# A change to a kernel

A Trainium2 kernel in raw Bass. Each change is traced through the code before it is run; then its result is given, and at the end why.

## The inputs

From the reference program:

~~~python
D_MODEL = 1024
BATCH = 1
SEQ = 512
DEPTH = 2
N_META = 16
ROPE_THETA = 500000.0
EPS = 1e-6
Q_BLOCK = 128
CHUNK = 128
NEG = -1e30
MLA_HEADS = 8
MLA_NOPE = 64
MLA_ROPE = 32
MLA_QK = MLA_NOPE + MLA_ROPE
MLA_V = 64
MLA_Q_RANK = 384
MLA_KV_RANK = 256
SSD_HEADS = 8
SSD_HEAD_DIM = 64
SSD_INNER = SSD_HEADS * SSD_HEAD_DIM
SSD_GROUPS = 2
SSD_STATE = 64
SSD_CONV = 5
SSD_CONV_CH = SSD_INNER + 2 * SSD_GROUPS * SSD_STATE
DIFF_HEADS = 4
DIFF_QK = 64
DIFF_V = 2 * DIFF_QK
DIFF_ROPE = DIFF_QK // 4
MLSTM_HEADS = 4
MLSTM_QK = 64
MLSTM_V = 128
D_MIX = MLA_HEADS * MLA_V + SSD_INNER + DIFF_HEADS * DIFF_V + MLSTM_HEADS * MLSTM_V
D_FF = -(-8 * D_MODEL // (3 * 256)) * 256
IN_COLS = sum(IN_SPLITS)
kernel_name = 'hybrid_mla_ssd_diff_mlstm_encoder'
~~~

The reference program's inputs, by name, type and shape:

~~~text
x: float32 [1, 512, 1024]
meta_tokens: float32 [16, 1024]
attn_norm_g: float32 [2, 1024]
w_in: float32 [2, 1024, 5056]
mla_q_norm_g: float32 [2, 384]
mla_kv_norm_g: float32 [2, 256]
mla_w_uq: float32 [2, 384, 768]
mla_w_ukv: float32 [2, 256, 1024]
mla_q_head_g: float32 [2, 96]
mla_k_head_g: float32 [2, 96]
mla_out_g: float32 [2, 512]
ssd_conv_w: float32 [2, 5, 768]
ssd_conv_b: float32 [2, 768]
ssd_dt_bias: float32 [2, 2, 8]
ssd_a_log: float32 [2, 2, 8]
ssd_d: float32 [2, 8]
ssd_norm_g: float32 [2, 512]
diff_q_head_g: float32 [2, 64]
diff_k_head_g: float32 [2, 64]
diff_lambda: float32 [2, 4, 64]
diff_out_g: float32 [2, 128]
mlstm_i_bias: float32 [2, 2, 4]
mlstm_f_bias: float32 [2, 2, 4]
mlstm_out_g: float32 [2, 128]
w_out: float32 [2, 2048, 1024]
ffn_norm_g: float32 [2, 1024]
w_ffn_in: float32 [2, 1024, 5632]
w_ffn_out: float32 [2, 2816, 1024]
~~~

## The kernel

This version passes the check below. Parts that the changes do not touch are left out, as marked.

~~~python
from contextlib import ExitStack
import numpy as np
import concourse.bass as bass
from concourse import mybir
FP32 = mybir.dt.float32
FP32R = mybir.dt.float32r
ALU = mybir.AluOpType
ACT = mybir.ActivationFunctionType
AX = mybir.AxisListType
DEPTH, D_MODEL, N_META, SEQ = 2, 1024, 16, 512
EPS, NEG = 1e-6, -1e30
P = 128
T = N_META + SEQ
HALF = T // 2
KD = D_MODEL // P
TILES = [(i * P, min(P, T - i * P)) for i in range(-(-T // P))]
NT = len(TILES)
# ... lines 18 to 23 stand in the diff
ML_H, ML_QK, ML_V = 4, 64, 128
D_FF = 2816
KF = D_FF // P
KM = 16
XS, BM, CM, MISC, ZT, MO, DQ, DK, MQ, MK, MV, CQ, CKV, DV = 0, 4, 5, 6, 7, 11, 15, 19, 23, 25, 27, 31, 34, 36
N_IN = 40
G_SSD, G_ML = 15, 31
SLOT = KD * P
S_OUT1, S_OUT2 = N_IN, N_IN + KD
# ... lines 33 to 35 left out
RAW = 2
PARTS = 2
N_RAW = N_SLOT + 1
UQ_HEADS = 3
G_OUT1, G_OUT2, G_FIN, G_FOUT = N_IN, N_IN + KD, N_IN + 2 * KD, N_IN + 2 * KD + 2 * KF
N_GROUP = G_FOUT + KD
# ... lines 42 to 45 left out
NDEC = 2 * SSD_H + 2 * ML_H
C_ML, C_DT, C_NM = 2 * SSD_H, NDEC, NDEC + 2 * SSD_H
NCOL = C_NM + 2 * ML_H
def layout(fields):
    at, out = 0, {}
    for name, n in fields:
# ... lines 52 to 58 stand in the diff
                         ("conv_w", 6 * TAPS), ("conv_b", 6), ("ssd_g", 4), ("ssd_d", SSD_H), ("dq_g", 1), ("dk_g", 1),
                         ("diff_out_g", 1), ("ml_out_g", 1), ("bias", 1), ("a_log", 1), ("i_bias", 1), ("lam", 4 * DIFF_QK),
                         ("lambda_init", 2)])
STEPS_SSD, STEPS_ML, STEPS = 2 * SSD_H * NT, 2 * ML_H * NT, 2 * (SSD_H + ML_H) * NT
N_ATT_M = MLA_H * NT
N_ATT = N_ATT_M + 2 * DIFF_H * NT
SQ_D, SQ_S, SQ_C, SQ_M = 0, 8, 12, 17
N_SQ = SQ_M + 2 * MLA_H
RS_A, RS_D, RS_S, RS_C, RS_M, RS_F = 0, 1, 9, 10, 12, 12 + 2 * MLA_H
N_RS = RS_F + 1
JOB_UNITS = {4: (SQ_C, 3, RS_C), 6: (SQ_C + 3, 2, RS_C + 1)}
# ... lines 70 to 72 left out
        self.sem, self.per = sem, per
    def at(self, layer, k):
        return layer * self.per + k
def trunk(nc, x_t, w_stream, w_heads, params, consts, out):
    ctx = ExitStack()
    with ctx:
        def sb(name, shape, dtype=FP32):
# ... lines 80 to 82 left out
        def signal(name, per):
            return Signal(ctx.enter_context(nc.semaphore(name)), per)
        h = sb("h", [P, KD, T])
        proj_at = nc.sbuf_base
        proj = sb("proj", [P, N_IN * T])
        proj_r = overlaid("proj_r", [P, N_IN * T], FP32R, proj_at)
        mix = sb("mix", [P, KM * T], FP32R)
        raw = sb("raw", [P, RAW, SLOT])
        parts_at = nc.sbuf_base
        parts = sb("parts", [P, PARTS, 2, SLOT], FP32R)
        w_head = overlaid("w_head", [P, 4, SLOT], FP32, parts_at)
# ... lines 94 to 98 left out
        rstd = sb("rstd", [P, T])
# ... lines 100 to 102 left out
        qh = sb("qh", [P, 2, WIDE])
        kh = sb("kh", [P, 2, T])
# ... lines 105 to 108 left out
        con = sb("con", [P, N_CONST])
# ... lines 110 to 124 left out
        pb = ctx.enter_context(nc.psum_tensor("pb", [P, 8, 512], FP32))
        def C(name, rows_=slice(0, P)):
            return con[rows_, CONST[name][0]:CONST[name][1]]
# ... lines 128 to 130 left out
        def tile_of(buf, k, a=0, b=T, rows_=slice(0, P)):
            return buf[rows_, k * T + a:k * T + b]
        def halves(ap):
            return ap.rearrange("p (a b) -> p a b", b=HALF)
        def pair(p, rows_=slice(0, P)):
            return pb[rows_, 2 * p:2 * p + 2, 0:HALF]
# ... lines 137 to 155 left out
        def mixed_parts(k):
            return tile_of(mix, k), tile_of(proj_r, MIXED[k])
        def act_parts(k):
            lead = tile_of(proj_r, k if k < DQ else k + KM)
# ... lines 160 to 163 left out
        def mask(d, j):
# ... lines 165 to 171 left out
            v = u - 2 * SSD_H
            return v // 2, v % 2, 2 * SSD_H + (v % 2) * ML_H + v // 2
# ... lines 174 to 201 stand in the diff
        def bank_pair(g):
            if G_SSD <= g < G_ML:
# ... lines 204 to 211 left out
        const_in = signal("const_in", 0)
        table_in = signal("table_in", 0)
# ... lines 214 to 216 left out
        cleared = signal("cleared", 0)
        loaded = [signal(f"loaded{s}", 0) for s in range(RAW)]
        head_in = [signal(f"head_in{s}", 1) for s in range(4)]
        lead_ready = signal("lead_ready", N_SLOT)
        split = signal("split", N_SLOT)
        mixed_lead = signal("mixed_lead", KD + 4)
        mixed = signal("mixed", KM)
        w_used = signal("w_used", N_SLOT)
        evac = signal("evac", N_GROUP)
# ... lines 226 to 230 left out
        sq_used = signal("sq_used", N_SQ)
        rs_ready = signal("rs_ready", N_RS)
        rs_used = signal("rs_used", 8 + 1 + 2 + 2 * MLA_H)
# ... lines 234 to 240 left out
        rows_ready = signal("rows_ready", 1)
        rows_split = signal("rows_split", 2)
# ... lines 243 to 250 stand in the diff
        tr_evac = signal("tr_evac", 7 * NT)
        cb_ps = signal("cb_ps", 2 * NT)
# ... lines 253 to 267 left out
        p_ps = signal("p_ps", 2 * MLA_H)
# ... lines 269 to 284 left out
        act_chain = signal("act_chain", 0)
        block = ctx.enter_context(nc.Block())
        @block.sync
        def _(sp):
            for k in range(KD):
# ... lines 290 to 305 stand in the diff
                    for c in range(4):
                        sp.dma_start(w_head[:, c, :], w_heads[4 * l + c, :, :]).then_inc(head_in[c].sem, 16)
            for k in range(KD):
                sp.wait_ge(evac.sem, evac.at(DEPTH - 1, G_FOUT + k + 1))
                sp.dma_start(out[:, k, :], h[:, k, N_META:T]).then_inc(stored.sem, 16)
            sp.wait_ge(stored.sem, 16 * KD)
        @block.gpsimd
        def _(pool):
            nc.gpsimd.memset(v_tok[:, :], 0.0).then_inc(cleared.sem, 1)
            nc.gpsimd.memset(mbuf[:, :, :], 0.0).then_inc(cleared.sem, 1)
# ... lines 316 to 322 stand in the diff
                pool.wait_ge(lead_ready.sem, n + 1)
                nc.gpsimd.tensor_tensor(parts[:, n % PARTS, 1, :], w, parts[:, n % PARTS, 0, :].bitcast(FP32),
                                        ALU.subtract).then_inc(split.sem, 1)
            def mixed_split(l, k):
                lead, other = mixed_parts(k)
                nc.gpsimd.tensor_copy(lead, tile_of(proj, MIXED[k])).then_inc(mixed_lead.sem, 1)
                pool.wait_ge(mixed_lead.sem, mixed_lead.at(l, k + 1))
                nc.gpsimd.tensor_tensor(other, tile_of(proj, MIXED[k]), lead.bitcast(FP32), ALU.subtract).then_inc(mixed.sem, 1)
            for l in range(DEPTH):
                for s in range(N_SLOT):
                    rest(l, s)
# ... lines 334 to 345 stand in the diff
                    if MO + 1 <= s < MO + 5:
                        f = s - MO - 1
                        pool.wait_ge(o_tanh.sem, o_tanh.at(l, f + 1))
                        nc.gpsimd.tensor_scalar(tile_of(proj, MO + f), tile_of(proj, MO + f), 0.5, 0.5,
                                                ALU.mult, ALU.add).then_inc(o_sig.sem, 1)
                    if s == N_IN - 1:
                        pool.wait_ge(w_used.sem, w_used.at(l, N_IN))
                        pool.wait_ge(rs_used.sem, rs_used.at(l, 9))
# ... lines 354 to 360 left out
                        nc.gpsimd.tensor_tensor(tile_of(proj, DQ + t), tile_of(proj, DQ + t), C("cos_d"),
                                                ALU.mult).then_inc(qcos.sem, 1)
        @block.tensor
        def _(pe):
            def product(p, lhs_t, rhs, start, stop, rows_=slice(0, P)):
                for a in range(2):
                    last = nc.tensor.matmul(pb[rows_, 2 * p + a, 0:HALF], lhs_t, rhs[:, a * HALF:(a + 1) * HALF],
                                            start=start, stop=stop)
                return last
# ... lines 370 to 375 left out
                product(0, C("ones"), rstd2, True, True).then_inc(res_sum.sem, 1)
# ... lines 377 to 396 left out
            def beside(l, g, j, operand, chunks):
                if chunks[j][0] == 0 and chunks[j][1] > 0:
                    pe.wait_ge(evac.sem, evac.at(l, g))
                split_product(l, g, *chunks[j], operand)
# ... lines 401 to 410 left out
            def out_transposes(l, idx, src, i):
                b = 4 + idx % 2
                pe.wait_ge(tr_evac.sem, tr_evac.at(l, max(idx - 1, 0)))
                for f in range(4):
                    last = src(b, f, i)
                last.then_inc(tr_ready.sem, 1)
# ... lines 417 to 419 left out
                    return nc.tensor.transpose(pb[0:w, b, f * P:(f + 1) * P], tile_of(proj, tile0 + f, a, a + w), C("ident"))
                return one
            def to_features(buf):
                def one(b, f, i):
                    w = TILES[i][1]
# ... lines 425 to 432 stand in the diff
                        for k in range(KD):
# ... lines 434 to 444 stand in the diff
                    nc.tensor.matmul(o, kh[0:NDEC, 1, a:a + w], C("lin_i", slice(0, NDEC)), start=False, stop=False)
                    last = nc.tensor.matmul(o, mbuf[0:NDEC, 1, a:a + w], C("lin_sp", slice(0, NDEC)), start=False, stop=True)
                last.then_inc(cols_ps.sem, 1)
# ... lines 448 to 460 left out
                for u in range(2 * SSD_H):
                    hd, d, _ = unit(u)
                    if d == 0:
                        pe.wait_ge(y_evac.sem, y_evac.at(l, max(hd - 1, 0)))
                    for j, (_, kw) in enumerate(TILES):
# ... lines 466 to 469 left out
                        for i in blocks:
                            last = nc.tensor.matmul(pb[:, 6 + hd % 2, i * SSD_P:(i + 1) * SSD_P],
# ... lines 472 to 482 left out
                            product(1, C("perm_d"), tile_of(proj, DQ + u - 4), True, True).then_inc(rot_ready.sem, 1)
# ... lines 484 to 511 left out
                for n in range(STEPS_ML):
# ... lines 513 to 521 left out
                    for i in (range(j, NT) if d == 0 else range(j + 1)):
                        first = (j == 0 and i in (0, 3)) if d == 0 else (i, j) in ((0, 0), (3, 3))
                        c = (i % 3) * (ML_V + 1)
                        last = nc.tensor.matmul(pb[:, 4 + i // 3, c:c + ML_V + 1],
# ... lines 526 to 539 left out
                pe.wait_ge(loaded[n_uv % RAW].sem, 16 * (n_uv // RAW + 1))
                w_uv = raw[:, n_uv % RAW, :]
                pe.wait_ge(nd_evac.sem, nd_evac.at(l, 2 * ML_H))
                pe.wait_ge(rs_used.sem, rs_used.at(l, 11))
                def v_product(i):
                    a, wd = TILES[i]
                    pe.wait_ge(v_ready.sem, v_ready.at(l, max(i - 1, 0)))
                    for c in range(2):
                        last = nc.tensor.matmul(pb[0:wd, 4 + i % 2, 0:512], tile_of(proj, CKV + c, a, a + wd),
# ... lines 549 to 579 stand in the diff
                    if n < N_ATT_M and i == 0:
                        pe.wait_ge(roped.sem, roped.at(l, 8 + 2 * hd + 2))
                    product(n % 2, q, k, True, True).then_inc(s_ps.sem, 1)
                def turn(n):
# ... lines 584 to 587 left out
                    nc.tensor.transpose(pb[0:w, TAIL_O, 0:P], ebuf[:, n % 2, a:a + w], C("ident")).then_inc(tail_ps.sem, 1)
                    pe.wait_ge(pt_main.sem, pt_main.at(l, n))
                    for j, (a, w) in enumerate(TILES[:-1]):
                        last = nc.tensor.transpose(pb[:, TURN, j * P:(j + 1) * P], ebuf[:, n % 2, a:a + w], C("ident"))
                    last.then_inc(t_ps.sem, 1)
                def values(n):
                    _, _, v, dv, _, _, _ = att(n)
# ... lines 595 to 597 left out
                    for j, (_, w) in enumerate(TILES):
                        last = nc.tensor.matmul(pb[:, TAIL_O, P:P + dv], mbuf[0:w, n % 2, j * P:(j + 1) * P],
# ... lines 600 to 605 left out
                def first_prep(stage, hd):
                    pe.wait_ge(evac.sem, evac.at(l, N_IN))
# ... lines 608 to 611 left out
                for n in range(N_ATT_M):
                    hd, i = n // NT, n % NT
                    if n + 1 < N_ATT_M:
# ... lines 615 to 630 stand in the diff
                pe.wait_ge(tr_evac.sem, tr_evac.at(l, TR_OA + NT))
                scores(N_ATT_M)
                for n in range(N_ATT_M, N_ATT):
# ... lines 634 to 641 stand in the diff
                beside(l, G_OUT2 - 1, 0, mixed_parts, ((0, KD),))
                pe.wait_ge(o_evac.sem, o_evac.at(l, N_ATT))
# ... lines 644 to 647 left out
                pe.wait_ge(p_ready.sem, p_ready.at(l, N_ATT))
                pe.wait_ge(evac.sem, evac.at(l, G_OUT2))
# ... lines 650 to 670 left out
        def _(act):
            chained = [0]
            def link(ins):
                chained[0] += 1
                ins.then_inc(act_chain.sem, 1)
                act.wait_ge(act_chain.sem, chained[0])
# ... lines 677 to 717 left out
            def lead(l, s):
                l, s = l + s // N_SLOT, s % N_SLOT
                if l == DEPTH:
                    return
                n, r = l * N_SLOT + s, l * N_RAW + s + (s >= N_IN)
                act.wait_ge(loaded[r % RAW].sem, 16 * (r // RAW + 1))
                if n >= PARTS:
                    act.wait_ge(w_used.sem, n - PARTS + 1)
                if s == N_IN:
                    act.wait_ge(p_ps.sem, p_ps.at(l, 2 * MLA_H))
                nc.scalar.activation(parts[:, n % PARTS, 0, :], raw[:, r % RAW, :], ACT.Copy).then_inc(lead_ready.sem, 1)
            act.wait_ge(par_in.sem, 16)
            act.wait_ge(eps_ready.sem, 1)
            for l in range(DEPTH):
                if l == 0:
                    nc.scalar.preload_act_table_set("natural_log_exp_and_others")
# ... lines 734 to 741 stand in the diff
                    if g < G_SSD:
                        lead(l, g + 1)
                    if 0 <= g - 2 < 6:
                        f = g - 2
                        act.wait_ge(conv_ready.sem, conv_ready.at(l, f + 1))
                        nc.scalar.activation(tile_of(proj, f), kh[:, f % 2, :], ACT.Silu).then_inc(conv_act.sem, 1)
# ... lines 748 to 788 left out
                for n in range(STEPS_SSD, STEPS):
# ... lines 790 to 797 left out
                    if (v, j) == (4, 2):
                        act.wait_ge(rs_used.sem, rs_used.at(l, 9))
                        rsqrt(l, SQ_C + 3, 3, Q_RANK, rstd2)
                    if (v, j) == (6, 2):
                        act.wait_ge(rs_used.sem, rs_used.at(l, 10))
                        rsqrt(l, SQ_C + 5, 3, KV_RANK, rstd2)
                    if j == 1:
                        lead(l, G_ML + v + 1)
# ... lines 806 to 825 stand in the diff
                    if n + 1 < N_ATT_M:
# ... lines 827 to 846 stand in the diff
                out_squares(l, 2 * NT, o_dif)
                out_rstd(l, 2, DIFF_H)
                lead(l, S_OUT2 + 1)
                for k in range(KD):
                    lead(l, S_OUT2 + k + 2)
                    act.wait_ge(evac.sem, evac.at(l, G_OUT2 + k + 1))
# ... lines 853 to 869 left out
        def _(dve):
            chained = [0]
            def link(ins):
                chained[0] += 1
                ins.then_inc(dve_chain.sem, 1)
                dve.wait_ge(dve_chain.sem, chained[0])
            def gains(l, k, name, dst):
                lead, rest = dst(k)
# ... lines 878 to 896 left out
            def residual(l, g, k):
                dve.wait_ge(w_used.sem, w_used.at(l, slot_end(g)))
                nc.vector.tensor_tensor(halves(h[:, k, :]), halves(h[:, k, :]), pair(bank_pair(g)), ALU.add).then_inc(evac.sem, 1)
            def conv(l, f):
# ... lines 901 to 906 left out
                for s in shifts:
                    a, b = max(0, -s), T - max(0, s)
                    ins = nc.vector.scalar_tensor_tensor(out=acc[:, a:b], in0=src[:, a + s:b + s],
# ... lines 910 to 915 left out
            def normed(l, src, gain, rows_=slice(0, P), count=True):
                ins = nc.vector.scalar_tensor_tensor(out=src, in0=src, scalar=gain, in1=rstd2[rows_, :], op0=ALU.mult, op1=ALU.mult)
# ... lines 918 to 929 left out
            def exponents(l, n):
# ... lines 931 to 941 left out
                if (lo, hi) == (0, T):
                    ins = nc.vector.scalar_tensor_tensor(out=halves(e[:, 0:T]), in0=pair(0, rw), scalar=cols[rw, j, r:r + 1],
                                                         in1=halves(m), op0=ALU.add, op1=ALU.min)
                else:
                    for a, b in runs:
                        ins = nc.vector.scalar_tensor_tensor(out=e[:, a - lo:b - lo],
# ... lines 948 to 973 left out
            def ml_unit(l, v):
# ... lines 975 to 982 left out
                for i in range(NT):
# ... lines 984 to 987 left out
                    else:
                        ins = nc.vector.scalar_tensor_tensor(out=o, in0=num, scalar=den2[:, i:i + 1], in1=o, op0=ALU.mult, op1=ALU.add)
# ... lines 990 to 1017 left out
            def att_out(l, n):
                _, _, _, dv, _, i, hd = att(n)
# ... lines 1020 to 1022 left out
                src = pb[:, TAIL_O, P:P + dv]
# ... lines 1024 to 1026 left out
                else:
                    o = o_dif[:, i, (hd // 2) * dv:(hd // 2 + 1) * dv]
                    if hd % 2 == 0:
                        dve.wait_ge(o_ps.sem, o_ps.at(l, n + 1))
                        nc.vector.tensor_scalar(o, src, r, None, ALU.mult).then_inc(o_evac.sem, 1)
                    else:
                        link(nc.vector.tensor_tensor(r, r, neg_lam[:, :], ALU.mult))
                        dve.wait_ge(o_evac.sem, o_evac.at(l, n - NT + 1))
                        dve.wait_ge(o_ps.sem, o_ps.at(l, n + 1))
# ... lines 1036 to 1042 stand in the diff
                for k in range(KD):
                    if l == 0:
                        dve.wait_ge(x_in[k].sem, 16)
                    else:
                        dve.wait_ge(evac.sem, evac.at(l - 1, G_FOUT + k + 1))
# ... lines 1048 to 1054 left out
                for g in range(G_SSD):
# ... lines 1056 to 1059 left out
                    if g == MISC:
                        dve.wait_ge(table_in.sem, 16)
                        dve.wait_ge(evac.sem, evac.at(l, MISC + 1))
                        nc.vector.tensor_scalar(ebuf[d24, 0, :], tile_of(proj, MISC, rows_=d24), par_at(l, "bias", rows_=d24),
                                                C("sign", d24), ALU.add, ALU.mult).then_inc(dec_u.sem, 1)
                        lam = par_at(l, "lam", 0, 4 * DIFF_QK).rearrange("p (a b) -> p a b", b=DIFF_QK)
                        link(nc.vector.tensor_tensor(lam_p[:, :, :], lam[:, 0:4:2, :], lam[:, 1:4:2, :], ALU.mult))
# ... lines 1067 to 1072 stand in the diff
                        link(nc.vector.scalar_tensor_tensor(out=sp, in0=u, scalar=0.0, in1=ln, op0=ALU.max, op1=ALU.add))
                        link(nc.vector.tensor_scalar(dec, sp, ea[d24, :], -1.0, ALU.mult, ALU.mult))
                        link(nc.vector.tensor_copy(ig, tile_of(proj, MISC, rows_=slice(32, 32 + NDEC))))
                        link(nc.vector.tensor_scalar(ig, ig, par_at(l, "i_bias", rows_=d24), None, ALU.add))
# ... lines 1077 to 1118 left out
                        nc.vector.tensor_tensor(halves(sines), pair(1), halves(C("sin_d")), ALU.mult).then_inc(rot_used.sem, 1)
# ... lines 1120 to 1139 left out
                for n in range(STEPS_SSD, STEPS):
# ... lines 1141 to 1152 left out
                    if v - 1 in JOB_UNITS and j == 1:
                        s0, tiles, norm = JOB_UNITS[v - 1]
                        dve.wait_ge(rs_ready.sem, rs_ready.at(l, norm + 1))
                        t0, gain = (CQ, "q_g") if norm == RS_C else (CKV, "kv_g")
# ... lines 1157 to 1159 left out
                scale_out(l, N_IN - 2, tile_of(proj, N_IN - 2))
                out_sums(l, 0, ML_H)
                scale_out(l, N_IN - 1, tile_of(proj, N_IN - 1))
                def value(i):
# ... lines 1164 to 1191 stand in the diff
                                                              op0=ALU.mult, op1=ALU.mult)
                    if i == 0:
                        dve.wait_ge(o_sig.sem, o_sig.at(l, 4))
                    from_transposes(l, TR_OM + i, feature_block(proj, MO, i), i, True, gate)
                def value_and_scales(i):
# ... lines 1197 to 1202 stand in the diff
                    hd, i = n // NT, n % NT
# ... lines 1204 to 1221 stand in the diff
                    from_transposes(l, TR_OA + i, feature_block(proj, CQ, i), i, True, by_gain)
                row_max(l, N_ATT_M)
                for n in range(N_ATT_M, N_ATT):
# ... lines 1225 to 1232 stand in the diff
                att_out(l, N_ATT - 1)
                out_sums(l, 2, DIFF_H)
# ... lines 1235 to 1250 left out
                for j in range(KF):
# ... lines 1252 to 1259 left out
                    lead, rest = act_parts(j)
                    link(nc.vector.tensor_copy(lead, prod))
                    nc.vector.tensor_tensor(rest, prod, lead.bitcast(FP32), ALU.subtract).then_inc(act_ready.sem, 1)
# ... lines 1263 to 1266 left out
def _columns():
    cq, ckv, kr, z = 0, 384, 640, 672
# ... lines 1269 to 1278 stand in the diff
    heads = np.zeros((DEPTH, 4, P, SLOT), f)
    cols = _columns()
    v_at = N_IN
    order = np.r_[4:8, 12:16, 0:4, 8:12]
    for l in range(DEPTH):
        wi = np.concatenate([w_in[l], np.zeros((D_MODEL, 1), f)], 1)[:, cols]
        tiles = lambda w, kt: w.reshape(kt, P, -1, P).transpose(2, 1, 0, 3)
        ws[l, 0:N_IN] = tiles(wi, KD).reshape(N_IN, P, SLOT)
# ... lines 1287 to 1296 stand in the diff
        fi = tiles(w_fi[l], KD).reshape(2, KF, P, SLOT)
        dense[S_FIN:S_FOUT] = fi.transpose(1, 0, 2, 3).reshape(2 * KF, P, SLOT)
        fo = tiles(w_fo[l], KF).reshape(KD, P, KF * P)
# ... lines 1300 to 1303 left out
def _params(a):
    f = np.float32
    out = np.zeros((P, DEPTH, N_PARAM), f)
    def put(name, v, rows_=P):
        s, e = PARAM[name]
        for l in range(DEPTH):
            out[0:rows_, l, s:e] = v(l)
    tiled = lambda x, n: x.reshape(n, P).T
    put("attn_g", lambda l: tiled(a["attn_norm_g"][l], KD))
# ... lines 1313 to 1320 stand in the diff
    put("ssd_g", lambda l: tiled(a["ssd_norm_g"][l], 4))
    put("ssd_d", lambda l: np.broadcast_to(a["ssd_d"][l][None], (P, SSD_H)))
    put("dq_g", lambda l: np.concatenate([a["diff_q_head_g"][l]] * 2)[:, None])
# ... lines 1324 to 1334 left out
def _rope(rot, starts):
    f = np.float32
    r = rot // 2
    inv = (1.0 / (f(500000.0) ** (np.arange(0, rot, 2, dtype=f) / f(rot)))).astype(f)
    ang = (np.arange(T, dtype=f)[:, None] * inv[None, :]).astype(f)
    c, s = np.cos(ang).astype(f).T, np.sin(ang).astype(f).T
    cos, sin, perm = np.ones((P, T), f), np.zeros((P, T), f), np.zeros((P, P), f)
    for a in starts:
        cos[a:a + r], cos[a + r:a + rot] = c, c
        sin[a:a + r], sin[a + r:a + rot] = s, s
        for k in range(r):
            perm[a + r + k, a + k] = -1.0
            perm[a + k, a + r + k] = 1.0
    return cos, sin, perm
def _constants():
    f = np.float32
    out = np.zeros((P, N_CONST), f)
    def put(name, v):
        s, e = CONST[name]
        out[0:v.shape[0], s:e] = v
    put("ones", np.ones((P, P), f))
    put("ident", np.eye(P, dtype=f))
    put("ones_h", np.kron(np.eye(2, dtype=f), np.ones((64, 64), f)))
    key, query = np.arange(P)[:, None], np.arange(P)[None, :]
# ... lines 1359 to 1366 stand in the diff
        back = r // SSD_H if r < C_ML else (r - C_ML) // ML_H
        sel[(BW if back else FW) + r, r] = 1.0
# ... lines 1369 to 1378 left out
def kernel(**inputs):
# ... lines 1380 to 1383 left out
    stream, heads = _weights(a["w_in"], a["mla_w_uq"], a["mla_w_ukv"], a["w_out"], a["w_ffn_in"], a["w_ffn_out"])
# ... lines 1385 to 1398 left out
~~~

## The check

Each version is built for the chip and then run in the instruction-level simulator with its race detector on. The run must end, and the outputs must be finite and agree with the reference within bounds. A version can fail by a data race, a semaphore race, a deadlock, NaN or inf, wrong values, a read of memory that it has not written, or a refusal by the build. The simulator fills memory that was never written with NaN and refuses most reads of bytes that still belong to an earlier tile.

## Change 1, to the kernel above

~~~diff
--- before.py
+++ after.py
@@ -18,6 +18,7 @@
 WIDE = NT * P
 MLA_H, MLA_NOPE, MLA_ROPE, MLA_V = 8, 64, 32, 64
 MLA_QK = MLA_NOPE + MLA_ROPE
+MLA_ROWS = MLA_NOPE + 48
 Q_RANK, KV_RANK = 384, 256
 SSD_H, SSD_P, SSD_G, SSD_N, TAPS = 8, 64, 2, 64, 5
 DIFF_H, DIFF_QK, DIFF_V, DIFF_ROPE = 4, 64, 128, 16
@@ -52,7 +53,7 @@
         out[name] = (at, at + n)
         at += n
     return out, at
-CONST, N_CONST = layout([("ones", P), ("ident", P), ("mask", 6 * P), ("ones_h", P), ("perm_d", P), ("perm_m", P), ("cos_d", T), ("sin_d", T),
+CONST, N_CONST = layout([("ones", P), ("ident", P), ("mask", 6 * P), ("ones_h", P), ("perm_d", P), ("cos_d", T), ("sin_d", T),
                          ("cos_m", T), ("sin_m", T), ("rowsel", NDEC), ("lin_rs", NCOL), ("lin_i", NCOL), ("lin_sp", NCOL),
                          ("sign", 1)])
 PARAM, N_PARAM = layout([("attn_g", KD), ("ffn_g", KD), ("q_g", 3), ("kv_g", 2), ("qh_g", 1), ("kh_g", 1), ("mla_out_g", 4),
@@ -174,28 +175,28 @@
         def att(n):
             if n < N_ATT_M:
                 hd, i = n // NT, n % NT
-                return (qh[0:MLA_QK, hd % 2, i * P:(i + 1) * P], kh[0:MLA_QK, hd % 2, :],
+                return (qh[0:MLA_ROWS, hd % 2, i * P:(i + 1) * P], kh[0:MLA_ROWS, hd % 2, :],
                         lambda j: v_mla[0:TILES[j][1], j, hd * MLA_V:(hd + 1) * MLA_V], MLA_V, MLA_QK ** -0.5, i, hd)
             hd, i = (n - N_ATT_M) // NT, (n - N_ATT_M) % NT
             r = slice(64 * (hd % 2), 64 * (hd % 2) + 64)
             return (tile_of(proj, DQ + hd // 2, i * P, (i + 1) * P, r), tile_of(proj, DK + hd // 2, rows_=r),
                     lambda j: v_dif[0:TILES[j][1], j, (hd // 2) * DIFF_V:(hd // 2 + 1) * DIFF_V], DIFF_V, DIFF_QK ** -0.5, i, hd)
         def out1_part(n):
-            m, tiles = n - N_ATT_M, (KD - 2) * KD
-            a, b = m * tiles // (N_ATT - N_ATT_M), (m + 1) * tiles // (N_ATT - N_ATT_M)
-            return 1 + a // KD, a % KD, a % KD + b - a
-        def prepare(prep, n, stages=range(6)):
+            if n < N_ATT_M:
+                return (0, n - (N_ATT_M - KD)) if n >= N_ATT_M - KD else None
+            return 2 + (n - N_ATT_M) // KD, (n - N_ATT_M) % KD
+        def prepare(prep, n, stages=range(5)):
             hd, i = n // NT, n % NT
-            stage, ahead = ((2, 1), (4, 1), (5, 1), (0, 2), (1, 2))[i]
+            stage, ahead = ((3, 1), (4, 1), (0, 2), (1, 2), (2, 2))[i]
             if hd + ahead < MLA_H and stage in stages:
                 prep(stage, hd + ahead)
         def opening(value, turned_out, prep):
-            order = [value, value, prep, value, prep, value, prep, value, prep, turned_out, turned_out, prep,
-                     turned_out, turned_out, prep, turned_out, prep, prep]
+            order = [value, value, prep, prep, value, value, prep, value, prep, turned_out, turned_out, prep,
+                     turned_out, turned_out, prep, prep, turned_out, prep]
             for k, step in enumerate(order):
                 c = order[:k].count(step)
                 if step == prep:
-                    step(c % 6, c // 6)
+                    step(c % NT, c // NT)
                 else:
                     step(c)
         TURN, TAIL_O = 4, 5
@@ -243,8 +244,8 @@
         cols_ps = signal("cols_ps", 1)
         cols_ready = signal("cols_ready", 1)
         enm_ready = signal("enm_ready", 1)
-        rot_ready = signal("rot_ready", 8 + 2 * MLA_H)
-        rot_used = signal("rot_used", 8 + 2 * MLA_H)
+        rot_ready = signal("rot_ready", 8)
+        rot_used = signal("rot_used", 8)
         roped = signal("roped", 8 + 2 * MLA_H)
         qcos = signal("qcos", 8)
         tr_ready = signal("tr_ready", 7 * NT)
@@ -290,16 +291,18 @@
                 sp.dma_start(h[:, k, :], x_t[:, k, :]).then_inc(x_in[k].sem, 16)
                 if k == 0:
                     sp.dma_start(par[:, :, :], params).then_inc(par_in.sem, 16)
-                    sp.dma_start(con[:, 0:2 * P], consts[:, 0:2 * P]).then_inc(const_in.sem, 16)
+                    for n in range(RAW):
+                        sp.dma_start(raw[:, n, :], w_stream[n, :, :]).then_inc(loaded[n].sem, 16)
+            sp.dma_start(con[:, 0:2 * P], consts[:, 0:2 * P]).then_inc(const_in.sem, 16)
+            sp.dma_start(con[:, 2 * P:N_CONST], consts[:, 2 * P:N_CONST]).then_inc(table_in.sem, 16)
             def released(r):
                 l, s = r // N_RAW, r % N_RAW
                 return (v_ps.sem, v_ps.at(l, NT)) if s == N_IN else (split.sem, split.at(l, s + 1 if s < N_IN else s))
             for n in range(DEPTH * N_RAW):
                 l, s = n // N_RAW, n % N_RAW
-                if n == RAW:
-                    sp.dma_start(con[:, 2 * P:N_CONST], consts[:, 2 * P:N_CONST]).then_inc(table_in.sem, 16)
-                if n >= RAW:
-                    sp.wait_ge(*released(n - RAW))
+                if n < RAW:
+                    continue
+                sp.wait_ge(*released(n - RAW))
                 sp.dma_start(raw[:, n % RAW, :], w_stream[n, :, :]).then_inc(loaded[n % RAW].sem, 16)
                 if s == N_IN:
                     sp.wait_ge(w_used.sem, w_used.at(l, N_IN))
@@ -316,7 +319,6 @@
             nc.gpsimd.memset(qh[:, :, :], 0.0).then_inc(cleared.sem, 1)
             nc.gpsimd.memset(cols[:, :, :], 0.0).then_inc(cleared.sem, 1)
             nc.gpsimd.memset(o_tok[:, :, :], 0.0).then_inc(cleared.sem, 1)
-            pool.wait_ge(table_in.sem, 16)
             def rest(l, s):
                 n = l * N_SLOT + s
                 w = raw[:, raw_slot(l, s), :]
@@ -334,12 +336,13 @@
                     if s == G_SSD:
                         lead, other = tile_of(proj_r, BM), tile_of(proj_r, CM)
                         if l == 0:
+                            pool.wait_ge(table_in.sem, 16)
                             nc.gpsimd.tensor_copy(sel_r[:, :], C("rowsel"))
                         pool.wait_ge(cb_ps.sem, cb_ps.at(l, 2 * NT))
                         nc.gpsimd.tensor_copy(lead, rows).then_inc(rows_split.sem, 1)
                         pool.wait_ge(rows_split.sem, rows_split.at(l, 1))
                         nc.gpsimd.tensor_tensor(other, rows, lead.bitcast(FP32), ALU.subtract).then_inc(rows_split.sem, 1)
-                    if s == S_OUT1 + 1:
+                    if s == S_OUT1 + 2:
                         pool.wait_ge(tr_evac.sem, tr_evac.at(l, TR_OA + NT))
                         for k in range(KD, KD + 4):
                             mixed_split(l, k)
@@ -425,8 +428,6 @@
                     return nc.tensor.transpose(pb[:, b, f * P:f * P + w], buf[0:w, i, f * P:(f + 1) * P],
                                                C("ident")[0:w, 0:w])
                 return one
-            pe.wait_ge(const_in.sem, 16)
-            pe.wait_ge(cleared.sem, 5)
             for l in range(DEPTH):
                 for g in range(G_SSD):
                     if g == 0:
@@ -434,11 +435,13 @@
                             pe.wait_ge(xg_ready.sem, xg_ready.at(l, k + 1))
                             pe.wait_ge(evac.sem, evac.at(l, 0))
                             split_product(l, 0, k, k + 1, xg_parts)
+                        pe.wait_ge(const_in.sem, 16)
                         residual_sum(l, 1)
                     else:
                         dense(l, g, xg_parts)
                 pe.wait_ge(evac.sem, evac.at(l, G_SSD))
                 pe.wait_ge(rows_ready.sem, rows_ready.at(l, 1))
+                pe.wait_ge(cleared.sem, 5)
                 for i, (a, w) in enumerate(TILES):
                     o = pb[0:w, 7, i * NCOL:(i + 1) * NCOL]
                     nc.tensor.matmul(o, rows[:, a:a + w], C("lin_rs"), start=True, stop=False)
@@ -549,31 +552,29 @@
                                                 w_uv[:, c * 512:(c + 1) * 512], start=(c == 0), stop=(c == 1))
                     last.then_inc(v_ps.sem, 1)
                 def prep(stage, hd):
-                    side, what = stage // 3, stage % 3
+                    side = stage // 3
                     e = 2 * hd + side
-                    rws = slice(0, MLA_QK)
-                    if what == 0:
-                        pe.wait_ge(rot_used.sem, rot_used.at(l, 8 + e))
+                    rws = slice(0, MLA_ROWS)
+                    if stage in (0, 3):
                         pe.wait_ge(rs_ready.sem, rs_ready.at(l, RS_M + e))
-                        c_w = 0 if side else 1 + hd // UQ_HEADS
-                        pe.wait_ge(head_in[c_w].sem, 16 * (l + 1))
-                        if side == 0:
-                            w, m, n, t0 = w_head[:, c_w, :], MLA_QK, 3, CQ
-                            o = (hd % UQ_HEADS) * 3 * MLA_QK
-                        else:
-                            w, m, n, t0 = w_head[:, c_w, :], MLA_NOPE, 2, CKV
-                            o = hd * 2 * MLA_NOPE
-                        for c in range(n):
-                            last = product(3, w[:, o + c * m:o + (c + 1) * m], tile_of(proj, t0 + c), c == 0, c == n - 1,
-                                           slice(0, m))
+                    if stage == 0:
+                        pe.wait_ge(head_in[1 + hd // UQ_HEADS].sem, 16 * (l + 1))
+                    if stage in (0, 1):
+                        w = w_head[:, 1 + hd // UQ_HEADS, :]
+                        o = (hd % UQ_HEADS) * 3 * MLA_ROWS
+                        for c in ((0,), (1, 2))[stage]:
+                            last = product(3, w[:, o + c * MLA_ROWS:o + (c + 1) * MLA_ROWS], tile_of(proj, CQ + c), c == 0, c == 2, rws)
+                        if stage == 1:
+                            last.then_inc(p_ps.sem, 1)
+                    elif stage == 3:
+                        pe.wait_ge(head_in[0].sem, 16 * (l + 1))
+                        for c in range(2):
+                            o = (2 * hd + c) * MLA_NOPE
+                            last = product(3, w_head[:, 0, o:o + MLA_NOPE], tile_of(proj, CKV + c), c == 0, c == 1, slice(0, MLA_NOPE))
                         last.then_inc(p_ps.sem, 1)
-                    elif what == 1:
+                    else:
                         pe.wait_ge(p_copy.sem, p_copy.at(l, e + 1))
                         norm_sum(l, SQ_M + e, 1, 3, rws)
-                    else:
-                        pe.wait_ge(rs_used.sem, rs_used.at(l, 11 + e + 1))
-                        product(3, C("perm_m", rws)[:, 0:MLA_QK], (qh, kh)[side][rws, hd % 2, 0:T], True, True,
-                                rws).then_inc(rot_ready.sem, 1)
                 def scores(n):
                     q, k, _, _, _, i, hd = att(n)
                     pe.wait_ge(p_ready.sem, p_ready.at(l, max(n - 1, 0)))
@@ -615,16 +616,18 @@
                         scores(n + 1)
                     turn(n)
                     prepare(prep, n)
+                    if out1_part(n):
+                        g, k = out1_part(n)
+                        pe.wait_ge(mixed.sem, mixed.at(l, KD))
+                        pe.wait_ge(rs_ready.sem, rs_ready.at(l, RS_M + 2 * MLA_H))
+                        beside(l, G_OUT1 + g, 0, mixed_parts, ((k, k + 1),))
                     if n >= 1:
                         values(n - 1)
-                    if i == 0 and hd + 1 < MLA_H:
-                        prep(3, hd + 1)
                 values(N_ATT_M - 1)
                 pe.wait_ge(o_evac.sem, o_evac.at(l, N_ATT_M))
                 for i in range(NT):
                     out_transposes(l, TR_DV + i, to_tokens(DV), i)
-                pe.wait_ge(mixed.sem, mixed.at(l, KD))
-                beside(l, G_OUT1, 0, mixed_parts, ((0, KD),))
+                beside(l, G_OUT1 + 1, 0, mixed_parts, ((0, KD),))
                 for i in range(NT):
                     pe.wait_ge(oscaled.sem, oscaled.at(l, NT + i + 1))
                     out_transposes(l, TR_OA + i, to_features(o_tok), i)
@@ -634,8 +637,8 @@
                     if n + 1 < N_ATT:
                         scores(n + 1)
                     turn(n)
-                    g, a, b = out1_part(n)
-                    beside(l, G_OUT1 + g, 0, mixed_parts, ((a, b),))
+                    g, k = out1_part(n)
+                    beside(l, G_OUT1 + g, 0, mixed_parts, ((k, k + 1),))
                     if n > N_ATT_M:
                         values(n - 1)
                 values(N_ATT - 1)
@@ -734,8 +737,8 @@
                     for k in range(KD):
                         act.wait_ge(x_in[k].sem, 16)
                         residual_square(l, 0, k)
-                    lead(l, 0)
-                    lead(l, 1)
+                        if k < PARTS:
+                            lead(l, k)
                 residual_rstd(l, 0)
                 nc.scalar.preload_act_table_set("silu_and_others")
                 for g in range(1, G_SSD + 1):
@@ -806,20 +809,20 @@
                 act.wait_ge(nd_evac.sem, nd_evac.at(l, 2 * ML_H))
                 out_squares(l, 0, o_ml)
                 out_rstd(l, 0, ML_H)
-                rws = slice(0, MLA_QK)
+                rws = slice(0, MLA_ROWS)
                 def prep(stage, hd):
-                    side, what = stage // 3, stage % 3
+                    side = stage // 3
                     e = 2 * hd + side
-                    if what == 0:
+                    if stage in (1, 3):
                         act.wait_ge(p_copy.sem, p_copy.at(l, e + 1))
                         act.wait_ge(sq_used.sem, sq_used.at(l, SQ_M + e - 1))
                         nc.scalar.activation(sq[rws, (SQ_M + e) % 2, :], (qh, kh)[side][rws, hd % 2, 0:T],
                                              ACT.Square).then_inc(sq_ready.sem, 1)
-                    elif what == 1:
+                    elif stage in (2, 4):
                         act.wait_ge(rs_used.sem, rs_used.at(l, 11 + e))
                         rsqrt(l, SQ_M + e + 1, 3, MLA_QK, rstd2, rws)
-                for s in range(8):
-                    prep(s % 6, s // 6)
+                for s in range(NT + 3):
+                    prep(s % NT, s // NT)
                 softmax(l, 0)
                 for n in range(N_ATT_M):
                     hd, i = n // NT, n % NT
@@ -827,20 +830,19 @@
                         softmax(l, n + 1)
                     turned(l, n)
                     prepare(prep, n)
-                    if i == 0 and hd + 1 < MLA_H:
-                        prep(3, hd + 1)
-                    if hd == MLA_H - 1 and i in (1, 2):
-                        lead(l, S_OUT1 + i - 1)
+                    if n in (N_ATT_M - KD - 2, N_ATT_M - KD - 1):
+                        lead(l, S_OUT1 + n - (N_ATT_M - KD - 2))
                 act.wait_ge(o_evac.sem, o_evac.at(l, N_ATT_M))
                 out_squares(l, NT, o_tok)
                 out_rstd(l, 1, 1)
+                lead(l, S_OUT1 + 2)
                 softmax(l, N_ATT_M)
                 for n in range(N_ATT_M, N_ATT):
                     if n + 1 < N_ATT:
                         softmax(l, n + 1)
                     turned(l, n)
-                    g, a, b = out1_part(n)
-                    if a == 0:
+                    g, k = out1_part(n)
+                    if k == 0:
                         lead(l, S_OUT1 + g + 1)
                 lead(l, S_OUT2)
                 act.wait_ge(o_evac.sem, o_evac.at(l, N_ATT))
@@ -1036,7 +1038,6 @@
                         nc.vector.scalar_tensor_tensor(out=o, in0=src, scalar=r, in1=o, op0=ALU.mult, op1=ALU.add).then_inc(o_evac.sem, 1)
             nc.vector.memset(eps[:, :], EPS).then_inc(eps_ready.sem, 1)
             dve.wait_ge(par_in.sem, 16)
-            dve.wait_ge(cleared.sem, 5)
             for l in range(DEPTH):
                 if l:
                     dve.wait_ge(w_used.sem, w_used.at(l, 0))
@@ -1067,6 +1068,7 @@
                         nc.vector.reduce_sum(lam_s[:, :], lam_p[:, :, :], axis=AX.X).then_inc(lam_sum.sem, 1)
                     if g == MISC + 3:
                         dve.wait_ge(conv_act.sem, conv_act.at(l, 6))
+                        dve.wait_ge(cleared.sem, 5)
                         dve.wait_ge(dec_ln.sem, dec_ln.at(l, 1))
                         u, ln = ebuf[d24, 0, :], ebuf[d24, 1, :]
                         dec, sp, ig = kh[d24, 0, :], mbuf[d24, 1, 0:T], kh[d24, 1, :]
@@ -1164,28 +1166,30 @@
                     w = TILES[i][1]
                     dve.wait_ge(v_ps.sem, v_ps.at(l, i + 1))
                     nc.vector.tensor_copy(v_mla[0:w, i, :], pb[0:w, 4 + i % 2, :]).then_inc(v_ready.sem, 1)
-                rws, kr = slice(0, MLA_QK), slice(MLA_NOPE, MLA_QK)
+                rws, kr = slice(0, MLA_ROWS), slice(MLA_NOPE, MLA_ROWS)
                 def prep(stage, hd):
-                    side, what = stage // 3, stage % 3
+                    side = stage // 3
                     e = 2 * hd + side
                     buf = (qh, kh)[side]
-                    if what == 0:
+                    if stage in (1, 3):
                         dve.wait_ge(s_ps.sem, s_ps.at(l, max(hd - 1, 0) * NT))
                         dve.wait_ge(p_ps.sem, p_ps.at(l, e + 1))
                         if side == 1:
                             nc.vector.tensor_copy(buf[kr, hd % 2, 0:T], tile_of(proj, MISC, rows_=kr))
-                        m = slice(0, MLA_QK if side == 0 else MLA_NOPE)
+                        m = slice(0, MLA_ROWS if side == 0 else MLA_NOPE)
                         nc.vector.tensor_copy(halves(buf[m, hd % 2, 0:T]), pair(3, m)).then_inc(p_copy.sem, 1)
                         dve.wait_ge(p_copy.sem, p_copy.at(l, e + 1))
-                    elif what == 1:
+                    elif stage in (2, 4):
                         dve.wait_ge(rs_ready.sem, rs_ready.at(l, RS_M + e + 1))
                         normed(l, buf[rws, hd % 2, 0:T], par_at(l, ("qh_g", "kh_g")[side], rows_=rws), rws)
-                    else:
-                        dve.wait_ge(rot_ready.sem, rot_ready.at(l, 8 + e + 1))
-                        t0, src = rstd[kr, :], buf[kr, hd % 2, 0:T]
-                        nc.vector.tensor_tensor(halves(t0), pair(3, kr), halves(C("sin_m", kr)), ALU.mult).then_inc(rot_used.sem, 1)
+                        dve.wait_ge(rs_used.sem, rs_used.at(l, 11 + e + 1))
+                        half = MLA_ROPE // 2
+                        first, second = slice(MLA_NOPE, MLA_NOPE + half), slice(96, 96 + half)
+                        src = buf[kr, hd % 2, 0:T]
+                        nc.vector.tensor_tensor(rstd[second, :], buf[first, hd % 2, 0:T], C("sin_m", first), ALU.mult)
+                        link(nc.vector.tensor_tensor(rstd[first, :], buf[second, hd % 2, 0:T], C("sin_m", second), ALU.mult))
                         link(nc.vector.tensor_tensor(src, src, C("cos_m", kr), ALU.mult))
-                        nc.vector.tensor_tensor(src, src, t0, ALU.add).then_inc(roped.sem, 1)
+                        nc.vector.tensor_tensor(src, src, rstd[kr, :], ALU.add).then_inc(roped.sem, 1)
                 def mlstm_turned(i):
                     def gate(dst, src):
                         return nc.vector.scalar_tensor_tensor(out=dst, in0=src, scalar=par_at(l, "ml_out_g"), in1=dst,
@@ -1197,6 +1201,8 @@
                     value(i)
                     if i == 1:
                         out_scales(l, 0, ML_H, o_ml)
+                dve.wait_ge(evac.sem, evac.at(l, N_IN))
+                link(nc.vector.memset(rstd[64:96, :], 0.0))
                 opening(value_and_scales, mlstm_turned, prep)
                 row_max(l, 0)
                 for n in range(N_ATT_M):
@@ -1204,18 +1210,17 @@
                     if n + 1 < N_ATT_M:
                         row_max(l, n + 1)
                     turned_tail(l, n)
-                    prepare(prep, n, (0, 2, 5))
+                    prepare(prep, n, (1, 3))
                     if n >= 1:
                         att_out(l, n - 1)
-                    prepare(prep, n, (1, 4))
-                    if i == 0 and hd + 1 < MLA_H:
-                        prep(3, hd + 1)
+                    prepare(prep, n, (2, 4))
                 att_out(l, N_ATT_M - 1)
+                residual(l, G_OUT1, 0)
                 for i in range(NT):
                     from_transposes(l, TR_DV + i, v_dif[0:TILES[i][1], i, :], i, op=copy)
                 out_sums(l, 1, 1)
                 out_scales(l, 1, 1, o_tok)
-                residual(l, G_OUT1, 0)
+                residual(l, G_OUT1 + 1, 1)
                 for i in range(NT):
                     def by_gain(dst, src, i=i):
                         return nc.vector.tensor_tensor(dst, src, par_at(l, "mla_out_g", 0, 4).unsqueeze(2).to_broadcast([P, 4, TILES[i][1]]), ALU.mult)
@@ -1225,8 +1230,8 @@
                     if n + 1 < N_ATT:
                         row_max(l, n + 1)
                     turned_tail(l, n)
-                    g, a, b = out1_part(n)
-                    if b == KD:
+                    g, k = out1_part(n)
+                    if k == KD - 1:
                         residual(l, G_OUT1 + g, g)
                     if n > N_ATT_M:
                         att_out(l, n - 1)
@@ -1269,10 +1274,13 @@
     xbc, dt, dq = 1184, 1952, 1968
     dk, dv, mq, mk, mv, mo, mi, mf = 2480, 2992, 3504, 3760, 4016, 4528, 5040, 5048
     run = lambda a, n: list(range(a, a + n))
-    misc = run(dt, 16) + run(mf, 8) + [-1] * 8 + [-1] * 16 + run(mi, 8) + [-1] * 8 + run(kr, 32) + [-1] * 32
+    misc = run(dt, 16) + run(mf, 8) + [-1] * 8 + [-1] * 16 + run(mi, 8) + [-1] * 8 + run(kr, 16) + [-1] * 16 + run(kr + 16, 16) + [-1] * 16
     return np.array(run(xbc, 768) + misc + run(z, 512) + run(mo, 512) + run(dq, 512) + run(dk, 512) + run(mq, 256)
                     + run(mk, 256) + run(mv, 512) + run(cq, 384) + run(ckv, 256) + run(dv, 512))
-_HEAD = np.array(list(range(MLA_ROPE, MLA_QK)) + list(range(MLA_ROPE)))
+_HALF = MLA_ROPE // 2
+_HEAD = np.array(list(range(MLA_ROPE, MLA_QK)) + list(range(_HALF)) + [MLA_QK] * 16 + list(range(_HALF, MLA_ROPE)))
+def _padded(x):
+    return np.concatenate([x, np.zeros(x.shape[:-1] + (1,), x.dtype)], -1)[..., _HEAD]
 def _weights(w_in, w_uq, w_ukv, w_out, w_fi, w_fo):
     f = np.float32
     ws = np.zeros((DEPTH, N_RAW, P, SLOT), f)
@@ -1287,10 +1295,10 @@
         kv = w_ukv[l].reshape(2, P, MLA_H, MLA_NOPE + MLA_V)
         ws[l, v_at] = kv[..., MLA_NOPE:].transpose(1, 0, 2, 3).reshape(P, SLOT)
         heads[l, 0] = kv[..., :MLA_NOPE].transpose(1, 2, 0, 3).reshape(P, SLOT)
-        uq = w_uq[l].reshape(3, P, MLA_H, MLA_QK)[..., _HEAD].transpose(2, 1, 0, 3).reshape(MLA_H, P, 3 * MLA_QK)
+        uq = _padded(w_uq[l].reshape(3, P, MLA_H, MLA_QK)).transpose(2, 1, 0, 3).reshape(MLA_H, P, 3 * MLA_ROWS)
         for hd in range(MLA_H):
-            o = (hd % UQ_HEADS) * 3 * MLA_QK
-            heads[l, 1 + hd // UQ_HEADS, :, o:o + 3 * MLA_QK] = uq[hd]
+            o = (hd % UQ_HEADS) * 3 * MLA_ROWS
+            heads[l, 1 + hd // UQ_HEADS, :, o:o + 3 * MLA_ROWS] = uq[hd]
         dense = ws[l, v_at + 1 - N_IN:]
         wo = tiles(w_out[l], KM)[:, :, order].reshape(KD, P, 2, SLOT)
         dense[S_OUT1:S_OUT2], dense[S_OUT2:S_FIN] = wo[:, :, 0], wo[:, :, 1]
@@ -1313,8 +1321,8 @@
     put("ffn_g", lambda l: tiled(a["ffn_norm_g"][l], KD))
     put("q_g", lambda l: tiled(a["mla_q_norm_g"][l], 3))
     put("kv_g", lambda l: tiled(a["mla_kv_norm_g"][l], 2))
-    put("qh_g", lambda l: a["mla_q_head_g"][l][_HEAD][:, None], MLA_QK)
-    put("kh_g", lambda l: a["mla_k_head_g"][l][_HEAD][:, None], MLA_QK)
+    put("qh_g", lambda l: _padded(a["mla_q_head_g"][l])[:, None], MLA_ROWS)
+    put("kh_g", lambda l: _padded(a["mla_k_head_g"][l])[:, None], MLA_ROWS)
     put("mla_out_g", lambda l: tiled(a["mla_out_g"][l], 4))
     put("conv_w", lambda l: a["ssd_conv_w"][l].reshape(TAPS, 6, P).transpose(2, 1, 0).reshape(P, 6 * TAPS))
     put("conv_b", lambda l: tiled(a["ssd_conv_b"][l], 6))
@@ -1359,8 +1367,10 @@
     put("mask", np.concatenate([np.where(query >= key, 0, NEG), np.zeros((P, 4 * P)), np.where(query <= key, 0, NEG)], 1).astype(f))
     cos, sin, perm = _rope(DIFF_ROPE, (0, 64))
     put("cos_d", cos), put("sin_d", sin), put("perm_d", perm)
-    cos, sin, perm = _rope(MLA_ROPE, (MLA_NOPE,))
-    put("cos_m", cos), put("sin_m", sin), put("perm_m", perm)
+    cos, sin, _ = _rope(MLA_ROPE, (MLA_NOPE,))
+    for a, b, t in ((64, 64, 1.0), (96, 80, -1.0)):
+        out[a:a + 16, slice(*CONST["cos_m"])] = cos[b:b + 16]
+        out[a:a + 16, slice(*CONST["sin_m"])] = sin[b:b + 16] if t > 0 else np.negative(sin[b:b + 16])
     FW, BW, MF, MB = 0, 32, 64, 96
     sel, rs, ig, sp = (np.zeros((P, n), f) for n in (NDEC, NCOL, NCOL, NCOL))
     for r in range(NDEC):
~~~

### Trace

1. The hunks, in order.
 - `MLA_ROWS` = 112 is new. `perm_m` leaves `CONST`. `att` takes q and k rows 0:112.
 - `out1_part`, `prepare` and `opening` get new schedules: five prep stages for six.
 - `rot_ready` and `rot_used` shrink to 8 per layer.
 - Sync: raw slots 0 and 1 load early, and the constants load after the x tiles.
 - Pool: the `table_in` wait moves to G_SSD, and the late mixed split moves to `S_OUT1 + 2`.
 - PE: the `const_in` and `cleared` waits move later, `prep` is rewritten, and group G_OUT1 runs inside MLA attention.
 - ACT: early leads, `prep`, lead positions.
 - DVE: the `cleared` wait moves, rotary uses shifted partitions, `rstd[64:96]` is zeroed, residuals move.
 - Host: MISC columns, `_HEAD`, `_padded`, uq stride, gains, cos and sin tables.

2. Host layout. MISC columns: 16+8+8+16+8+8 = 64, then 16+16+16+16 = 128. So key rotary halves sit at rows 64:80 and 96:112, zeros between. `_HEAD` is 64+16+16+16 = 112, with index 96 the appended zero. Three heads take 3·3·112 = 1008 columns, within the 1024 slot. Gains have 112 rows. The layouts agree.

3. Rotary arithmetic. The old perm gave −x2·s in the first half and x1·s in the second. Now `sin_m[64:80]` = s and `sin_m[96:112]` = −s. `rstd[second]` = x1·s and `rstd[first]` = −x2·s, the same. `cos_m[96:112]` comes from rows 80:96. Rows 80:96 of `src` are zero for q (zero weights), for k (zero MISC columns), and through zero gains. The mean square still divides by `MLA_QK` = 96. Values match.

4. Who writes `rstd[80:96]` before the add reads `rstd[kr]`? `link(nc.vector.memset(rstd[64:96, :], 0.0))`, after `evac.at(l, N_IN)`, on both layers. Later rotary writes touch only 64:80 and 96:112, so the zeros stay for all 16 uses. Input projections, the users of the old rstd, are evacuated by that wait.

5. DVE operands. First product: both inputs start at 64, output at 96. Second: both at 96, output at 64. The add: both at 64. The Trainium skill's VectorE page warns of two SBUF inputs starting in different quadrants; none do here. Slices 64:112 and 96:112 stay inside the partitions.

6. Does the add read `rstd[second]` too early, since that write carries no increment? Two linked instructions stand after it on the same queue, and each is waited for. The skill's VectorE page says a same-engine read needs a semaphore or one intervening op to be safe; here two ops, each waited for, lie between. `normed`'s result is guarded by the new wait `rs_used.at(l, 11 + e + 1)`, the count PE formerly awaited. The sequence is ordered.

7. Prep schedule. `opening` holds 5 values, 5 turned_out and 8 preps: head 0 stages 0–4, head 1 stages 0–2. ACT runs `range(NT + 3)` = 8. At n=0 stage 3 of head 1, at n=1 stage 4, at n=2,3,4 stages 0,1,2 of head 2. Last: n=30 stage 3 and n=31 stage 4 of head 7. DVE's two `prepare` calls take (1, 3) and (2, 4); stage 0 does nothing there. Every stage occurs once.

8. Overwriting qh of a live head? At i=3 of head hd, stage 1 writes `qh[hd % 2]` for head hd+2 after `s_ps` reaches (hd+1)·5. PE issues score 5hd+4 at the start of that iteration, so the wait is both sufficient and reachable. `scores` for the next head waits `roped`, counted at i=1 by the stage 4 add. This closes.

9. Banks 6 and 7 (pair 3). Stage 0 opens accumulation, stage 1 closes it one iteration later. Between them scores use banks 0–3, turns bank 4, tail and values bank 5: disjoint, so the bits survive. Stages 0 and 3 wait `rs_ready` for RS_M+e, the previous ACT read of the norm. Stages 2 and 4 wait `p_copy`. With the permutation product gone, no DVE read of pair 3 follows the rsqrt, so the removed `rot_used` wait guarded nothing left.

10. G_OUT1 in MLA attention. `out1_part` gives k = 0..7 at n = 32..39; preps ended at n=31. PE also waits `rs_ready` RS_M+16 = 28, the last rsqrt. `bank_pair`'s body is left out; whichever free pair the later diff loop uses beside scores and turns fits here equally. For n = 40..79, g = 2..6 with k = 0..7: forty parts; g=1 is done whole between, g=7 at the end.

11. Leads. At n=30 ACT issues slot 40 after stage 3 of head 7; its `p_ps` 16 is that stage's increment, so all `w_head` reads are over before the overlaid `parts` are written. Slot 41 at n=31 needs `w_used` 40, past already. Slot 42 follows `out_rstd` and needs `w_used` 41, given at n=39. The diff loop leads 43..47.

12. Deadlock through Pool? At s=42 Pool first needs lead 42, given before the diff loop, then `tr_evac` for OA, which waits on DVE `residual(G_OUT1 + 1)` only after PE has run that group from slot 41, split earlier. PE's group 41 needs `evac` 41 from `residual(l, G_OUT1, 0)`, which DVE issues before the DV evacuations PE queues. The chain resolves. The splits of mixed tiles 0..7 are in omitted lines; by the order of the printed Pool code they stand at s = N_IN−1 or earlier, before slot 40.

13. Startup. Raw 0 and 1 increment `loaded[0]` and `loaded[1]` once; the loop skips n<2. PE meets `const_in` before the first ones product. `table_in` is awaited by DVE at MISC before cos or sin, and by Pool before `rowsel`; `cos_d` comes later. `cleared` precedes the printed DVE use of `mbuf` and the PE reads of `mbuf`, `v_tok`. `conv`'s and the gain buffers' lines are partly left out; printed ACT reads `kh` from conv, which Pool never clears.

14. Weighing. No fault was followed to a failure. The riskiest new access is the add's read of `rstd[80:96]` and `rstd[96:112]`; the linked memset and the linked second product with the linked cosine product close it. Residual doubt sits in the deferred `cleared` wait and omitted bank lines. The forecast is a pass.

Verdict before the run: it passes the check (chance of passing: 80 in 100).

### Result

The version passed the check.

## Why change 1 passed

A near version failed with a data race:

~~~text
PsumBankConflict: PSUM bank conflict (core 0): PE WRITE(pb) and the earlier Activation READ(pb) both use PSUM bank 6, partitions 0-31, and nothing orders them: the earlier instruction is Activation instruction #349 and engine PE is only synchronized with Activation instructions through #348.
Prior Instruction I-20186 : ACT Activation wait:S[sq_used]>=33 out=[dt.float32@rstd2_set:[[528, 112], [1, 528]]] in=[dt.float32@pb_set+3072:[[4096, 112], [512, 2], [1, 264]], dt.float32@eps_set:[[1, 112], [1, 1]], 0.010416666666666666, 0] func=ActivationFunctionType.Ln  update:S[act_chain]++1
[cut]
~~~

From that version to this one:

~~~diff
--- before.py
+++ after.py
@@ -620,4 +620,5 @@
                         g, k = out1_part(n)
                         pe.wait_ge(mixed.sem, mixed.at(l, KD))
+                        pe.wait_ge(rs_ready.sem, rs_ready.at(l, RS_M + 2 * MLA_H))
                         beside(l, G_OUT1 + g, 0, mixed_parts, ((k, k + 1),))
                     if n >= 1:
~~~

One place to break is the first output-group product inside MLA attention. `prep` accumulates and norms in `pair(3)`, banks 6 and 7, and the last such read is ACT's `Ln` for e = 15: `sq_used` 33 = SQ_M + 15 + 1, scale 1/96, 112 partitions. ACT issues it at n = 31, after `softmax(l, 32)`. PE starts `beside(l, G_OUT1 + g, 0, ...)` at n = 32, and the message shows PE writing bank 6.

Attention waits do not cover that read. The `roped` wait for head 7 comes with `scores(35)`, issued at n = 34. `mixed` concerns the operand, not the bank. In the passing version `pe.wait_ge(rs_ready.sem, rs_ready.at(l, RS_M + 2 * MLA_H))` waits for count 12 + 16 = 28, which includes the rsqrt holding that read.

The near version differs by that one line. Its message names the `Ln` as Activation instruction #349 and says PE is synchronized only through #348. The PE instruction is cut from the message; it is likely the n = 32 product.

The rule comes from the message and the Trainium skill's PSUM page: two engines on one bank and quadrant need an order.

On a chip. No chip run of this version is shown, and a pass in the simulator leaves that open.

The trace in hindsight. The forecast was right; steps 9 and 10 held the deciding lines, yet the wait was never tied to pair 3.

Step 10 is too loose in "fits here equally": the diff loop has no preps, while here bank 6 is prep's until `rs_ready` reaches 28, so the pair fits only because of the wait that the step names, and without it the near version raced. The words rested on the left-out `bank_pair` body.

Step 14 put the greatest risk in the `rstd` add and touched this one only as a doubt over the omitted bank lines. Step 12's place for mixed tiles 0..7 was a guess.

The recounted numbers in steps 7, 8 and 11 stand. The pass settles, in the simulator, the doubts over the deferred `cleared` wait and the omitted bank lines.

To carry over. When matmuls are moved earlier into a loop whose PSUM banks another stage still uses, find the last engine read of those banks and check that PE waits for a count that includes that read, not just for its operands.
